# A change to a kernel

A Trainium2 kernel in raw Bass. Each change is traced through the code before it is run; then its result is given, and at the end why.

## The inputs

From the reference program:

~~~python
D_MODEL = 1024
BATCH = 1
SEQ = 1024
DEPTH = 1
GLA_HEADS = 4
GLA_KEY_DIM = D_MODEL // 2
GLA_VALUE_DIM = D_MODEL
GLA_HEAD_K = GLA_KEY_DIM // GLA_HEADS
GLA_HEAD_V = GLA_VALUE_DIM // GLA_HEADS
GATE_RANK = 16
GATE_NORMALIZER = 16.0
CHUNK = 64
POOL_GROUPS = 4
POOL_WIDTH = D_MODEL // 2
POOL_GROUP_W = POOL_WIDTH // POOL_GROUPS
POOL_OUT_GROUP_W = D_MODEL // POOL_GROUPS
POOL_WINDOWS = (2, 4, 8, 16)
N_BRANCHES = 2
D_FF = -(-8 * D_MODEL // (3 * 256)) * 256
IN_WIDTH = 2 * GLA_KEY_DIM + 2 * GLA_VALUE_DIM + 2 * GATE_RANK + POOL_WIDTH + N_BRANCHES * D_MODEL
EPS = 1e-6
ML_HEADS = 4
ML_QK = 64
ML_V = 128
ML_CONV = 4
ML_CHUNK = 64
MLA_HEADS = 8
MLA_NOPE = 64
MLA_ROPE = 32
MLA_V = 64
MLA_Q_RANK = 256
MLA_KV_RANK = 128
ROPE_THETA = 10000.0
Q_BLOCK = 128
D_FF_2 = 4 * D_MODEL
ML_WIDTH = ML_HEADS * ML_V
MLA_WIDTH = MLA_HEADS * MLA_V
MIX_WIDTH = ML_WIDTH + MLA_WIDTH
QK_COLS = 2 * ML_HEADS * ML_QK
GATE_COLS = 2 * ML_HEADS
_drawn_inputs = setup_inputs
def setup_inputs(seed=0):
    out = dict(first_inputs(seed))
    for name, value in second_inputs(seed + 1).items():
        if name != "x":
            out[name + "_2"] = value
    return out
def setup_inputs(seed=0):
    import zlib
    import numpy as np
    out = dict(_drawn_inputs(seed))
    spreads = {}
    factors = {'b_decay_fwd': 3.6,
     'b_decay_bwd': 3.493,
     'conv_b_2': 23.009,
     'q_norm_2': 6.955,
     'kv_norm_2': 4.3,
     'ml_head_norm_2': 8.0}
    for name, (base, spread) in spreads.items():
        noise = np.random.default_rng([zlib.crc32(name.encode()), seed]).standard_normal(out[name].shape)
        drawn = base * np.exp(spread * noise) if base else spread * noise
        out[name] = jnp.asarray(drawn.astype(out[name].dtype))
    for name, factor in factors.items():
        out[name] = (out[name] * factor).astype(out[name].dtype)
    return out
~~~

## The kernel

This version passes the check below. Parts that the changes do not touch are left out, as marked.

~~~python
import itertools
from contextlib import ExitStack
import concourse.bass as bass
from concourse import mybir
ALU = mybir.AluOpType
ACT = mybir.ActivationFunctionType
AX = mybir.AxisListType
F32 = mybir.dt.float32
F32R = mybir.dt.float32r
I32 = mybir.dt.int32
BF16 = mybir.dt.bfloat16
P = 128
D = 1024
T = 1024
KT = D // P
HALF = 512
EPS = 1e-6
GH = 4
C = T // P
# ... lines 20 to 22 left out
VEC_ROWS = [("norm_mix", 8), ("gla_norm", 8), ("pool_scale", 8), ("norm_ffn", 8), ("norm_final", 8),
            ("norm_pre_mix_2", 8), ("norm_post_mix_2", 8), ("norm_pre_mlp_2", 8),
            ("norm_post_mlp_2", 8), ("b_decay_fwd", 4), ("b_decay_bwd", 4), ("conv_w_2", 16),
            ("conv_b_2", 4), ("ml_head_norm_2", 4), ("q_norm_2", 2), ("kv_norm_2", 1)]
VEC = {}
NVEC = 0
for _name, _n in VEC_ROWS:
    VEC[_name] = NVEC
# ... lines 31 to 33 left out
U_IN = 0
# ... lines 35 to 61 left out
IN_OUTS = ("22", "11", "21", "12")
# ... lines 63 to 112 left out
    for first, versions, at, free in ((0, (1, 2, 3), [order.index(r) for r in range(7)], 7),
                                      (P2, (4, 5, 6, 7), [5, 1, 2, 0, 4, 3, 6], 7)):
# ... lines 115 to 152 left out
SEMS = ("in_sum in_hi in_lo in_product in_first in_post t_fresh t_gained "
        "p_norm pt_out w_hi w_split unit_done sq_done sq_added norm_sum norm_mean rstd_ready hi_ready lo_ready "
        "consts_ready vec_loaded vec_t xt_tr cols_ready xt_ev x_spilled gla_loaded "
        "qk_loaded v_loaded r_loaded wup_zero z_ready vt_ready sc_ready kdt_ready kv_ready "
        "o_ready o_sum o_stored z_log vtok_ready e_ready sc_fwd kdtok_ready osq_ready r_silu o_rstd o_hi "
        "rmask_ready z_min la_ready b_step dec_ready qk_weighted sc_tile state_step o_norm o_gate "
        "o_lo wpool_loaded u_loaded yb_ready gates_sig merged_hi pool_consts pool_step "
# ... lines 160 to 178 stand in the diff
         "latent_lo": ("in_lo", N_IN_SEQ),
         "q_copied": ("in_first", N_INP),
         "q_a": ("in_sum", 4 * N_INP),
         "mixm_hi": ("in_product", N_IN_SEQ),
         "mixa_hi": ("in_post", len(IN_POST)),
         "y_scaled": ("t_fresh", 4),
# ... lines 185 to 191 stand in the diff
X1_BACK = (("sc_fwd", 4), ("sc_tile", 4), ("vt_ready", 8), ("o_ready", 8))
N_HID1 = len(PAIRS1)
BEFORE2 = {"b_hi": 12, "b_lo": 12, "t_made": 17, "t_hi": 16, "t_lo": 16, "h_floor": 3 * N_HID1,
           "h_square": 4 * N_HID1, "h_mixed": 4 * N_HID1,
           "hid_stored": (32 * ((N_HID1 + 1) // 2), 32 * (N_HID1 // 2))}
def two_block_kernel(nc, A, out):
    ctx = ExitStack()
    def dram(name, shape):
        return nc.dram_tensor(name, shape, F32, kind="Internal").ap()
    x_in = A["x"][0]
    w_in = A["w_in"][0].rearrange("(k p) n -> p k n", p=P)
# ... lines 203 to 215 left out
    x_d = dram("x_feature_major", (D, T))
# ... lines 217 to 221 left out
    def tile_of(t, j, n=1):
        return t[j * P:(j + n) * P, :].rearrange("(k p) t -> p k t", p=P)
    with ctx:
        def sb(name, shape, dt=F32, c=ctx):
            return c.enter_context(nc.sbuf_tensor(name, shape, dt))
        S = {n: ctx.enter_context(nc.semaphore(n)) for n in SEMS}
        for n in PAIRED:
            S[n] = [ctx.enter_context(nc.semaphore(f"{n}{i}")) for i in range(2)]
# ... lines 230 to 233 left out
        def count(name, *v):
            if name in ("op_landed", "x1_back"):
                return S[name][v[0]], (OPERANDS if name == "op_landed" else X1_BACK)[v[0]][1] + v[1]
            if len(v) == 2:
                return S[name][v[0]], LATER_PAIRED[name][1][v[0]] + v[1]
            return S[name], LATER[name][1] + v[0]
        def count2(name, *v):
# ... lines 241 to 248 stand in the diff
        whi = sb("w_hi_t", [P, 2, KT * P], F32R)
        wlo = sb("w_lo_t", [P, 2, KT * P], F32R)
        stage = sb("stage", [P, 2, T])
        ssq = sb("ssq", [P, T])
        rstd = sb("rstd", [P, T])
        ident = sb("ident", [P, P])
# ... lines 255 to 257 left out
        cols = sb("cols", [P, NVEC])
        small = sb("small", [P, 64])
        emcol = sb("emcol", [P, 32])
        bytok = sb("bytok", [P, 6 * C])
        gg = sb("gg", [P, KT])
        sb("to_whole_lines", [P, 120])
        def col(name, k):
            return cols[:, VEC[name] + k:VEC[name] + k + 1]
# ... lines 266 to 269 left out
        with ExitStack() as s:
# ... lines 271 to 277 left out
            bt = sb("bt", [P, T], F32, s)
            kdtok = sb("kdtok", [P, C, P], F32, s)
# ... lines 280 to 288 stand in the diff
        s_m2 = ExitStack()
        m2hi = sb("m2hi", [P, KT, T], F32R, s_m2)
        m2lo = sb("m2lo", [P, KT, T], F32R, s_m2)
        with ExitStack() as s:
# ... lines 293 to 295 left out
        with ExitStack() as s:
# ... lines 297 to 306 left out
        def at(name, shape, kb, dt=F32):
            return nc.alloc_sbuf_tensor_at(name, shape, dt, offset=LEFT + int(kb * KB))
        LEFT = 16512
        R0 = 75.5
# ... lines 311 to 349 left out
        def load_unit(sp, u, src, nk=KT, parts=None):
# ... lines 351 to 375 left out
            pool.tensor_tensor(hi, r, ones[:, 0:1].to_broadcast([P, nk * P]), ALU.mult).then_inc(S["w_hi"], 1)
            pool.wait_ge(S["w_hi"], u.times(1, 1))
            pool.tensor_tensor(lo, r, hi.bitcast(F32), ALU.subtract).then_inc(S["w_split"], 1)
# ... lines 379 to 475 left out
        def scale_hi(act, k, src, g, hi):
            act.activation(hi[:, k, :], src, ACT.Copy, scale=g).then_inc(S["hi_ready"], 1)
        def scale_lo(dve, at, k, src, g, hi, lo):
            dve.wait_ge(S["hi_ready"], at + k + 1)
            dve.scalar_tensor_tensor(out=lo[:, k, :], in0=src, scalar=g, in1=hi[:, k, :].bitcast(F32),
                                     op0=ALU.mult, op1=ALU.subtract).then_inc(S["lo_ready"], 1)
        OPERAND = {"mix": 0, "mix2": 12}
# ... lines 483 to 489 left out
        def store_dve(dve, u, first, before, pair=None):
# ... lines 491 to 494 left out
            dve.tensor_tensor(stage[:, u.par, :], PS[u.par if pair is None else pair][:, :], rstd[:, :],
                              ALU.mult).then_inc(S["unit_out"][u.par], 1)
        def store_act(act, u, dst):
            act.wait_ge(S["unit_out"][u.par], u.nth())
            act.dma_start(dst, stage[:, u.par, :]).then_inc(S["stored"][u.par], 16)
# ... lines 500 to 504 left out
        def all_stored(eng, counts):
            for i in range(2):
                eng.wait_ge(S["stored"][i], counts[i])
        N_CONST = 7
        def start_pool(pool):
            pool.memset(ident[:, :], 0.0).then_inc(S["consts_ready"], 1)
# ... lines 511 to 514 left out
            pool.affine_select(out=ident[:, :], in_=ident[:, :], compare_op=ALU.not_equal, fill=1.0, base=0,
                               pattern=[[-1, P]], channel_multiplier=1).then_inc(S["consts_ready"], 1)
            pool.affine_select(out=maskb[:, :], in_=maskb[:, :], compare_op=ALU.is_gt, fill=0.0, base=0,
# ... lines 518 to 581 stand in the diff
            dve.wait_ge(S["norm_mean"], 2)
            dve.wait_ge(S["consts_ready"], N_CONST)
# ... lines 584 to 589 stand in the diff
        def lr_load(sp):
            sp.dma_start(raw_lr.rearrange("p (k c) -> p k c", k=KT), w_in[:, :, LR0:LR0 + 32])\
              .then_inc(S["lr_landed"], 16)
        def lr_split(pool):
# ... lines 594 to 620 stand in the diff
        def piece(k, j):
            return acc[:, k, j * HALF:(j + 1) * HALF]
        in_firsts = [piece(0, 1), piece(4, 1)]
        in_u2 = [piece(0, 0), piece(5, 0)]
        in_u3 = piece(4, 0)
        in_s1, in_s2, in_s3 = piece(2, 1), piece(3, 1), piece(5, 1)
        in_out = [dict(zip(IN_OUTS, (piece(2, 0), piece(3, 0), piece(1, 0), piece(1, 1)))),
                  dict(zip(IN_OUTS, (piece(6, 0), piece(7, 0), piece(7, 1), piece(6, 1))))]
        in_raw = [raw[:, :, :].rearrange("p i (k c) -> p i k c", k=KT),
# ... lines 630 to 647 left out
        def in_single_load(sp, i):
            u = Step(U_IN + 1 + i)
            c = IN_SINGLE[i]
            sp.dma_start(raw[:, i, :].rearrange("p (k c) -> p k c", k=KT), w_in[:, :, c * P:(c + 1) * P])\
              .then_inc(S["w_landed"][u.par], 16)
# ... lines 653 to 679 stand in the diff
            dve.wait_ge(S["unit_done"], u.c + 1)
            dve.wait_ge(S["rstd_ready"], NORM_AT["mix"] + 1)
            dve.wait_ge(S["t_fresh"], 3)
            dve.wait_ge(S["x_spilled"], 16)
            for b in range(2):
                ins = dve.tensor_tensor(in_out[0][IN_OUTS[2 * i + b]], PS[i][:, b * HALF:(b + 1) * HALF],
                                        rstd[:, b * HALF:(b + 1) * HALF], ALU.mult)
            ins.then_inc(S["unit_out"][u.par], 1)
        def in_single_store(sp, i):
            u = Step(U_IN + 1 + i)
            sp.wait_ge(S["unit_out"][u.par], u.nth())
            for b in range(2):
                sp.dma_start(proj[IN_SINGLE[i] * P:(IN_SINGLE[i] + 1) * P, b * HALF:(b + 1) * HALF],
                             in_out[0][IN_OUTS[2 * i + b]]).then_inc(S["stored"][0], 16)
        def in_pair_load(sp, p):
            if p < 2:
                sp.wait_ge(S["w_split"], U_IN + 2 + p)
            else:
                sp.wait_ge(S["in_lo"], IN_AT[p - 2, 6] + 1)
            for i, c in enumerate(IN_PAIRS[p]):
                sp.dma_start(in_raw[side(p)][:, i, :, :], w_in[:, :, c * P:(c + 1) * P])\
                  .then_inc(S["w_landed"][side(p)], 16)
        def in_store(sp, p, what):
            sp.wait_ge(S["in_post"], IN_POST[p, what if what == "11" else what + "s"])
            i, j = int(what[0]) - 1, int(what[1]) - 1
            c = IN_PAIRS[p][i]
# ... lines 706 to 715 stand in the diff
            for p in range(N_INP):
                if p + 2 < N_INP:
                    in_pair_load(sp, p + 2)
# ... lines 719 to 728 left out
                if p == IN_LAST - 1:
                    sp.wait_ge(S["stored"][0], IN_STORED)
                    sp.dma_start(gq, proj[0:P, :]).then_inc(S["qk_loaded"], 16)
                    sp.dma_start(gk, proj[4 * P:5 * P, :]).then_inc(S["qk_loaded"], 16)
        def in_sum(pool, p, which):
            a11, a12, a21, a22 = in_blocks(p)
            if which == 1:
# ... lines 736 to 741 stand in the diff
                if p:
# ... lines 743 to 754 left out
        def in_hi(act, m):
# ... lines 756 to 761 left out
            else:
                act.wait_ge(S["unit_done"], U_IN + 2 + m // 2)
# ... lines 764 to 777 left out
        def in_product(pe, m):
# ... lines 779 to 787 left out
            if m == 0:
                pe.wait_ge(S["rstd_ready"], NORM_AT["mix"] + 1)
                pe.wait_ge(S["unit_out"][0], 1)
            if (p, r) == (1, 0):
                pe.wait_ge(S["unit_out"][0], 2)
            pe.wait_ge(S["in_lo"], m + 1)
            if r in T_OF:
                pe.wait_ge(S["lo_ready"], KT + T_OF[r] + 1)
                hi, lo = thi[T_OF[r]], tlo[T_OF[r]]
            else:
                pe.wait_ge(S["lo_ready"], KT)
                hi, lo = [part(t, *{0: (0, 0), 4: (1, 0), 6: (1, 1)}[r]) for t in (h1hi, h1lo)]
            out = in_bank(p, r)
            opens = r in ((0, 1, 2, 3))
            for k in range(4):
                wh, wl = in_ring(whi, m)[:, k * P:(k + 1) * P], in_ring(wlo, m)[:, k * P:(k + 1) * P]
                for i, (w, x) in enumerate(((wh, hi), (wh, lo), (wl, hi))):
                    mm = pe.matmul(out, w, x[:, k, :], start=(opens and k == 0 and i == 0), stop=(k == 3 and i == 2),
# ... lines 806 to 814 stand in the diff
                    pe.wait_ge(S["unit_out"][0], 1)
# ... lines 816 to 818 left out
        def in_first(act, p):
            act.wait_ge(S["in_product"], IN_AT[p, 0] + 1)
            if p < 2:
                act.wait_ge(S["t_fresh"], p + 1)
                act.wait_ge(S["x_spilled"], 16)
# ... lines 824 to 826 left out
        def t_hi(act, i):
            if i == 0:
# ... lines 829 to 834 stand in the diff
            for k in range(4):
# ... lines 836 to 845 stand in the diff
            in_hi(act, 0)
            t_hi(act, 3)
# ... lines 848 to 850 left out
            for m in range(N_IN_SEQ):
                p, r = IN_SEQ[m]
                if r == 0:
                    in_first(act, p)
# ... lines 855 to 861 stand in the diff
            for k in range(4):
                ins = dve.scalar_tensor_tensor(out=t2[:, k, :], in0=part(acc, 1, 1)[:, k, :],
                                               scalar=col("norm_mix", 4 + k), in1=t1[:, k, :],
                                               op0=ALU.mult, op1=ALU.subtract)
            ins.then_inc(S["t_fresh"], 1)
        def t34_dve(dve, i):
            if i == 0:
                dve.wait_ge(S["t_fresh"], 2)
            else:
                dve.wait_ge(S["lo_ready"], KT + 2)
                dve.wait_ge(S["t_fresh"], 3)
            for k in range(4):
                ins = dve.scalar_tensor_tensor(out=(t3, t4)[i][:, k, :], in0=part(acc, i, 0)[:, k, :],
                                               scalar=col("norm_mix", 4 * i + k), in1=t2[:, k, :],
                                               op0=ALU.mult, op1=ALU.subtract)
            ins.then_inc(S["t_fresh"], 1)
        def t_lo(dve, i):
            dve.wait_ge(S["hi_ready"], KT + i + 1)
            dve.wait_ge(S["t_fresh"], max(2, i + 1))
# ... lines 881 to 887 stand in the diff
            r = {"u2": 1, "u3": 2, "22": 3, "11": 4, "21": 5, "12": 6}.get(what)
            if r is None:
                t, j = in_out[side(p)][what[:2]], int(what[1]) - 1
                dve.wait_ge(S["in_post"], IN_POST[p, what[:2]])
                ins = dve.tensor_tensor(t, t, rstd[:, j * HALF:(j + 1) * HALF], ALU.mult)
            else:
                dve.wait_ge(S["in_product"], IN_AT[p, r] + 1)
                if what in IN_OUTS and p:
                    dve.wait_ge(S["stored"][side(p)], 64 * ((p + 1) // 2))
                if what == "u2":
                    dve.wait_ge(S["in_first"], p + 1)
                    ins = dve.tensor_tensor(in_u2[side(p)], in_bank(p, 1), in_firsts[side(p)], ALU.add)
                elif what == "11":
                    ins = dve.tensor_tensor(in_out[side(p)]["11"], in_bank(p, 4), rstd[:, 0:HALF], ALU.mult)
                else:
                    dve.wait_ge(S["in_post"], IN_POST[p, "u3" if what == "22" else "u2"])
                    out = in_u3 if what == "u3" else in_out[side(p)][what]
# ... lines 905 to 920 stand in the diff
            t_lo(dve, 3)
# ... lines 922 to 955 left out
        def decay(pe, h, d):
            for b in range(2):
                mm = pe.matmul(decay_bank(h, d)[:, b * HALF:(b + 1) * HALF], wup[:, d, h * P:(h + 1) * P],
# ... lines 959 to 965 stand in the diff
            dve.wait_ge(S["rmask_ready"], 1)
            r3 = rmask.rearrange("p (c t) -> p c t", c=C)
            dve.memset(r3[:, :, 0:1], 0.0).then_inc(S["rmask_ready"], 1)
        def gate_min(dve, h, d):
# ... lines 970 to 975 left out
            dve.tensor_scalar(mn[:, :], decay_bank(h, d)[:, :], col("b_decay_bwd" if d else "b_decay_fwd", h), 0.0,
# ... lines 977 to 1447 left out
                dve.tensor_tensor(a, ya_bank(j)[:, :], a, ALU.mult).then_inc(S["unit_out"][u.par], 1)
# ... lines 1449 to 1468 left out
                        sp.dma_start(acc[:, 4 * i:4 * i + 4, :], tile_of(x_d, 4 * i, 4)).then_inc(S["x_back"][i], 16)
# ... lines 1470 to 1943 left out
                dve.scalar_tensor_tensor(out=acc[:, k, :], in0=acc[:, k, :], scalar=col("norm_final", k),
                                         in1=r1, op0=ALU.mult, op1=ALU.mult).then_inc(S["fin_done"], 1)
        def spill2_act(act):
            act.wait_ge(S["fin_done"], FIN0 + KT)
            act.dma_start(tile_of(x2_d, 0, KT), acc[:, :, :]).then_inc(S["x_spilled"], 16)
# ... lines 1949 to 1976 left out
                    sp.dma_start(cb[:, :, 3:3 + T], tile_of(proj2, 0, 4)).then_inc(S["conv_loaded"], 16)
# ... lines 1978 to 2099 left out
        RP = slice(64, 128)
# ... lines 2101 to 2183 left out
        def rows_dve(dve):
# ... lines 2185 to 2190 left out
            dve.tensor_tensor(by_tile(rrow[1])[:, 1:C, :], by_tile(rrow[0])[:, 1:C, :],
                              by_tile(mrow)[:, 0:C - 1, P - 1:P].to_broadcast([4, C - 1, P]), ALU.add)\
# ... lines 2193 to 2199 stand in the diff
            dve.tensor_scalar(cq[:, t, :], cb[:, t, 3:3 + T], col("conv_w_2", 12 + t), col("conv_b_2", t),
                              ALU.mult, ALU.add).then_inc(S["conv_step"], 1)
            for k in range(3):
                dve.wait_ge(S["conv_step"], 4 * t + k + 1)
                dve.scalar_tensor_tensor(out=cq[:, t, :], in0=cb[:, t, k:k + T],
                                         scalar=col("conv_w_2", 4 * k + t), in1=cq[:, t, :],
                                         op0=ALU.mult, op1=ALU.add).then_inc(S["conv_step"], 1)
        ROT, VTH = x4[:, 0, :], x4[:, 3, :]
# ... lines 2208 to 2236 left out
        def mla_act(act):
# ... lines 2238 to 2255 left out
            for n, (h, i) in enumerate(NQ):
                N = (i + 1) * P
                act.wait_ge(S["s_stat"], n + 1)
                act.activation(x4[:, n % 4, 0:N], x4[:, n % 4, 0:N], ACT.Exp, bias=sm(n, 0), scale=-1.0,
                               accum_out=sm(n, 1)).then_inc(S["p_ready"], 1)
# ... lines 2261 to 2307 left out
                dve.tensor_tensor(x4[RO, 1, :], q[SW, :], ROT[SW, :], ALU.mult).then_inc(S["unit_out"][uq.par], 1)
# ... lines 2309 to 2429 left out
        def mlstm_sp(sp):
# ... lines 2431 to 2439 left out
            sp.wait_ge(S["s_ready"], 48)
# ... lines 2441 to 2443 left out
            for h in range(4):
                sp.dma_start(vTm[h], proj2[(4 + h) * P:(5 + h) * P, :]).then_inc(S["mv_loaded"], 16)
            sp.wait_ge(S["pv_ready"], 64)
            for h in range(4):
# ... lines 2448 to 2450 left out
                sp.dma_start(omT[h], proj2[(8 + h) * P:(9 + h) * P, :]).then_inc(S["r_bc_loaded"][h], 16)
        def logs_act(act, h):
            act.wait_ge(*count("logs_summed", 2 * h + 2))
            act.activation(logs[h], logs[h], ACT.Exp).then_inc(S["logs_exp"], 1)
        def query_weights_act(act, a):
            act.wait_ge(S["qw_loaded"], 64)
            act.activation(qw_rows[a][:, P:T], qw_rows[a][:, P:T], ACT.Exp).then_inc(S["qw_exp"], 1)
        def turned_at(h):
            return PS[h]
        def vtok_act(act, h):
# ... lines 2461 to 2467 stand in the diff
                act.wait_ge(S["h_turned"], h - 1)
            for i, blocks in enumerate(BY_BANK):
# ... lines 2470 to 2472 left out
                bank = PS[2 + (3 * h + i + 1) // 2 % 2][:, (3 * h + i + 1) % 2 * HALF:(3 * h + i + 1) % 2 * HALF + n]
                act.activation(num[h % 2][:, blocks[0]:blocks[-1] + 1, :], bank.rearrange("p (c e) -> p c e", e=E1), ACT.Copy)\
                   .then_inc(S["num_copied"], 1)
        def num_square(act, h):
# ... lines 2477 to 2479 left out
            act.activation(hsq[h % 2], num[h % 2][:, :, 0:P], ACT.Square).then_inc(S["h_squared"], 1)
# ... lines 2481 to 2515 left out
        def mlstm_pool(pool):
# ... lines 2517 to 2523 stand in the diff
                pool.tensor_tensor(row, row, negm[:, :].rearrange("p (o t) -> p o t", o=1).to_broadcast([P, C, P]),
                                   ALU.add).then_inc(S["logs_summed"], 1)
            pool.wait_ge(S["s_ready"], 32)
            pool.wait_ge(*count("logs_summed", 8))
# ... lines 2528 to 2533 left out
            for h in range(4):
# ... lines 2535 to 2537 left out
                if h % 2 == 0:
                    pool.wait_ge(*count("qw_exp", h // 2 + 1))
                pool.tensor_tensor(qw[h][s, P:T], qw_rows[h // 2][s, P:T], q2[h // 2][s, P:T], ALU.mult)\
                    .then_inc(S["qw_made"], 1)
            pool.wait_ge(S["s_ready"], 64)
# ... lines 2543 to 2554 left out
        def states(dve, a):
            dve.wait_ge(*count("qw_exp", a + 1))
            for i in range(NU):
                m = a * NU + i
                dve.wait_ge(*count("u_made", min(3 * (m // 3) + 3, 2 * NU)))
                if i == 0:
                    ins = dve.tensor_copy(state[a][:, 0, :], u_place(m))
                else:
                    dve.wait_ge(S["c_made"], m)
                    t = (i + 1) * P - 1
                    ins = dve.scalar_tensor_tensor(out=state[a][:, i, :], in0=state[a][:, i - 1, :],
# ... lines 2566 to 2572 left out
        def roots(dve, h):
# ... lines 2574 to 2578 left out
            for step in range(HS):
                if step not in (0, 3):
                    dve.wait_ge(S["h_step"], HS * h + step)
                if step == 0:
                    ins = dve.scalar_tensor_tensor(out=v, in0=den, scalar=-1.0, in1=em, op0=ALU.mult, op1=ALU.max)
                if step == 1:
                    ins = dve.tensor_tensor(v, den, v, ALU.max)
                if step == 2:
                    ins = dve.scalar_tensor_tensor(out=v, in0=v, scalar=EPS, in1=v, op0=ALU.mult, op1=ALU.mult)
                if step == 3:
                    dve.wait_ge(*count("h_squared", h + 1))
                    ins = dve.tensor_reduce(ss, hsq[h % 2], AX.X, ALU.add)
# ... lines 2591 to 2725 left out
        HT = (slice(0, HALF), slice(HALF, T))
# ... lines 2727 to 2746 left out
                        sp.dma_start(xrh[t][:, :, :], tile_of(x2_d, 0, KT)[:, :, HT[t]]).then_inc(S["x_back"][t], 16)
# ... lines 2748 to 3606 left out
        def end_turn_block(pe, i):
# ... lines 3608 to 3611 left out
            for c in range(4):
                tr = pe.transpose(PS[b][:, (4 * h + c) * P:(4 * h + c + 1) * P],
# ... lines 3614 to 3642 left out
        def end_rows(dve, first, n):
            for c in range(first, first + n):
                dve.wait_ge(S["rstd_ready"], NORM_AT["post_mlp"] + 1 + c // 4)
# ... lines 3646 to 3652 stand in the diff
                                         op0=ALU.mult, op1=ALU.add).then_inc(S["out_row"], 1)
# ... lines 3654 to 3670 left out
        def end_sp(sp):
            for c in range(C):
# ... lines 3673 to 3679 stand in the diff
            wup_sp(sp)
# ... lines 3681 to 3711 left out
            f2_pool(pool)
# ... lines 3713 to 3719 stand in the diff
            wo_act(act)
# ... lines 3721 to 3729 left out
        def _(pe):
# ... lines 3731 to 3740 left out
            f2_pe(pe)
# ... lines 3742 to 3752 stand in the diff
            wo_dve(dve)
# ... lines 3754 to 3761 left out
OUTS = [((1, T, D), "float32")]
# ... lines 3763 to 3773 left out
def kernel(**inputs):
# ... lines 3775 to 3783 left out
    shape, dtype = OUTS[0]
# ... lines 3785 to 3788 left out
~~~

## The check

Each version is built for the chip and then run in the instruction-level simulator with its race detector on. The run must end, and the outputs must be finite and agree with the reference within bounds. A version can fail by a data race, a semaphore race, a deadlock, NaN or inf, wrong values, a read of memory that it has not written, or a refusal by the build. The simulator fills memory that was never written with NaN and refuses most reads of bytes that still belong to an earlier tile.

## Change 1, to the kernel above

~~~diff
--- before.py
+++ after.py
@@ -160,19 +160,20 @@
         "pooled_ready merged_lo yb_scaled merged_ready g_again h_times y_made fin_done "
         "mla_loaded  rope_sin kr_copied vh_tok p_ready  ang_step "
         " cs_moved lat_loaded side_sq lat_sum lat_mean lat_rstd lat_normed   q_rope rs_inv mixa_lo s_stat "
-        "vh_t s_ready pt_ready pv_ready gates_loaded conv_loaded mv_loaded "
+        "vh_t s_ready pt_ready pv_ready gates_loaded norm_row mv_loaded "
         "f_log mq_stored qk_back qw_loaded c_made "
         "conv_silu mv_tok om_sig num_copied  h_rstd h_scaled h_turned h_gated  ml_consts "
         "m_step g_step conv_step st_w h_step mixm_lo am_t mv_t st_ready ho_ready "
         " x_added out_t out_ev x3_turned x3_out lr_landed row_squared").split()
-PAIRED = ("x_loaded o_back gab_loaded  r_stored stored unit_out w_landed x_back x1_spilled").split()
+PAIRED = ("half_ready o_back gab_loaded  r_stored stored unit_out w_landed x_back x1_spilled").split()
 LATER = {"sw_sum": ("z_log", 24), "sw_hi": ("e_ready", 32), "sw_lo": ("state_step", 56),
          "s_product": ("kv_ready", 16), "s_first": ("kdtok_ready", 8), "s_post": ("qk_weighted", 32),
          "s_pre": ("b_step", 24), "b_hi": ("vtok_ready", 8), "b_lo": ("la_ready", 8), "t_made": ("dec_ready", 8),
          "t_hi": ("osq_ready", 8), "t_lo": ("z_min", 8), "h_floor": ("o_norm", 16), "h_square": ("gates_sig", 16),
          "h_mixed": ("o_gate", 16), "op_hi": ("o_hi", 8), "op_lo": ("o_lo", 8), "y_gained": ("sc_ready", 8),
          "out_row": ("kdt_ready", 8), "x3_squared": ("g_step", 4), "x3_summed": ("conv_step", 16),
-         "logs_summed": ("xt_tr", 16), "logs_exp": ("xt_ev", 16), "qw_exp": ("vec_t", 1),
+         "logs_summed": ("xt_tr", 8), "logs_exp": ("xt_ev", 8), "qw_exp": ("vec_t", 2),
+         "conv_loaded": ("norm_row", 18),
          "qw_zero": ("consts_ready", 7), "qw_made": ("f_log", 3), "ones_set": ("yb_ready", 8),
          "kt_turned": ("yb_scaled", 8), "kw_made": ("o_sum", 8), "u_made": ("lat_sum", 4),
          "latent_hi": ("in_hi", N_IN_SEQ),
@@ -185,7 +186,7 @@
          "h_squared": ("t_gained", 1),
          "x3_last_spilled": ("mv_loaded", 64)}
 LATER_PAIRED = {"sw_landed": ("gab_loaded", (128, 128)), "hid_stored": ("o_back", (80, 16)),
-                "x3_back": ("x_loaded", (16, 16)), "x3_spilled": ("x1_spilled", (64, 64))}
+                "x3_back": ("half_ready", (8, 8)), "x3_spilled": ("x1_spilled", (64, 64))}
 OPERANDS = (("r_loaded", 64), ("v_loaded", 64), ("qk_loaded", 128), ("o_stored", 96), ("u_loaded", 64),
             ("gla_loaded", 64), ("wpool_loaded", 16))
 ODD_HEADS = (("merged_hi", 8), ("merged_lo", 8))
@@ -241,8 +242,8 @@
             if len(v) == 2:
                 return count(name, v[0], BEFORE2[name][v[0]] + v[1])
             return count(name, BEFORE2[name] + v[0])
-        S["out_stored"] = [ctx.enter_context(nc.semaphore(f"out_stored{i}")) for i in range(4)]
-        S["r_bc_loaded"] = [ctx.enter_context(nc.semaphore(f"r_bc_loaded{i}")) for i in range(4)]
+        S["x_loaded"] = [ctx.enter_context(nc.semaphore(f"x_loaded{i}")) for i in range(C)]
+        S["out_stored"], S["r_bc_loaded"] = S["x_loaded"][:4], S["x_loaded"][4:]
         PS = [ctx.enter_context(nc.psum_tensor(f"ps{i}", [P, T], F32)) for i in range(4)]
         acc = sb("acc", [P, KT, T])
         raw = sb("w_raw", [P, 2, KT * P])
@@ -280,9 +281,6 @@
             kd = sb("kd", [P, T], F32, s)
             mn = sb("mn", [P, T], F32, s)
             wup = sb("wup", [64, 2, HALF], F32, s)
-            with ExitStack() as s2:
-                xin = sb("xin", [P, C, T], F32, s2)
-                vrow = sb("vrow", [P, P], F32, s2)
             with ExitStack() as s2:
                 h1hi = sb("h1hi", [P, KT, T], F32R, s2)
                 h1lo = sb("h1lo", [P, KT, T], F32R, s2)
@@ -518,64 +516,123 @@
                                pattern=[[-1, P]], channel_multiplier=1).then_inc(S["consts_ready"], 1)
             pool.affine_select(out=negm[:, :], in_=negm[:, :], compare_op=ALU.is_ge, fill=-BIG, base=0,
                                pattern=[[1, P]], channel_multiplier=-1).then_inc(S["consts_ready"], 1)
+        def load_x(sp, c):
+            sp.dma_start(xin[:, c, :], x_in[c * P:(c + 1) * P, :]).then_inc(S["x_loaded"][c], 16)
+        def vec_row(name):
+            v = A[name][0] if len(A[name].shape) > 1 else A[name]
+            if len(v.shape) == 2:
+                v = v.rearrange("a n -> (a n)")
+            return v.rearrange("(k p) -> k p", p=P)
         def start_sp(sp):
-            def load_x(h):
-                sp.dma_start(xin[:, 4 * h:4 * h + 4, :],
-                             x_in[4 * h * P:(4 * h + 4) * P, :].rearrange("(c p) d -> p c d", p=P))\
-                  .then_inc(S["x_loaded"][h], 16)
-            load_x(0)
-            load_x(1)
-            for name, n in VEC_ROWS:
-                v = A[name][0] if len(A[name].shape) > 1 else A[name]
-                if len(v.shape) == 2:
-                    v = v.rearrange("a n -> (a n)")
-                sp.dma_start(vrow[VEC[name]:VEC[name] + n, :], v.rearrange("(k p) -> k p", p=P))\
-                  .then_inc(S["vec_loaded"], 16)
+            for c in range(4):
+                load_x(sp, c)
+            in_single_load(sp, 0)
+            for c in range(4, C):
+                load_x(sp, c)
+            lr_load(sp)
+            in_single_load(sp, 1)
+            for name, n in VEC_ROWS[1:]:
+                sp.dma_start(vrow[VEC[name]:VEC[name] + n, :], vec_row(name)).then_inc(S["vec_loaded"], 16)
+            in_pair_load(sp, 0)
+            sp.wait_ge(S["xt_ev"], C)
+            sp.dma_start(tile_of(x_d, 0, KT), acc[:, :, :]).then_inc(S["x_spilled"], 16)
+        def turn_block(pe, c):
+            pe.wait_ge(S["x_loaded"][c], 16)
+            if c >= 2:
+                pe.wait_ge(S["xt_ev"], c - 1)
+            for k in range(KT):
+                tr = pe.transpose(PS[2 + c % 2][:, k * P:(k + 1) * P], xin[:, c, k * P:(k + 1) * P], ident[:, :])
+            tr.then_inc(S["xt_tr"], 1)
         def start_pe(pe):
             pe.wait_ge(S["consts_ready"], N_CONST)
-            for h in range(2):
-                pe.wait_ge(S["x_loaded"][h], 16)
-                for k in range(KT):
-                    n = h * KT + k
-                    if n >= 4:
-                        pe.wait_ge(S["xt_ev"], n - 3)
-                    bank = PS[n % 4 // 2][:, n % 2 * HALF:n % 2 * HALF + HALF]
-                    for c in range(4):
-                        tr = pe.transpose(bank[:, c * P:(c + 1) * P],
-                                          xin[:, 4 * h + c, k * P:(k + 1) * P], ident[:, :])
-                    tr.then_inc(S["xt_tr"], 1)
-                    if n == 2 * KT - 5:
-                        pe.wait_ge(S["vec_loaded"], 16 * len(VEC_ROWS))
-                        pe.transpose(PS[2][:, 0:NVEC], vrow[0:NVEC, :], ident[0:NVEC, 0:NVEC]).then_inc(S["vec_t"], 1)
+            pe.wait_ge(S["norm_row"], 16)
+            pe.transpose(PS[0][:, 0:KT], vrow[0:KT, :], ident[0:KT, 0:KT]).then_inc(S["vec_t"], 1)
+            for c in range(6):
+                turn_block(pe, c)
+        def turn_vectors(pe):
+            pe.wait_ge(S["vec_loaded"], 16 * (len(VEC_ROWS) - 1))
+            pe.wait_ge(S["xt_ev"], C)
+            pe.transpose(PS[2][:, 0:NVEC], vrow[0:NVEC, :], ident[0:NVEC, 0:NVEC]).then_inc(S["vec_t"], 1)
+        def copy_block(act, c):
+            act.wait_ge(S["xt_tr"], c + 1)
+            act.activation(acc[:, :, c * P:(c + 1) * P],
+                           PS[2 + c % 2][:, :].rearrange("p (k t) -> p k t", k=KT), ACT.Copy).then_inc(S["xt_ev"], 1)
         def start_act(act):
-            for h in range(2):
-                for k in range(KT):
-                    n = h * KT + k
-                    if n == 2 * KT - 4:
-                        act.wait_ge(S["vec_t"], 1)
-                        act.activation(cols[:, :], PS[2][:, 0:NVEC], ACT.Copy).then_inc(S["cols_ready"], 1)
-                    act.wait_ge(S["xt_tr"], n + 1)
-                    act.activation(acc[:, k, h * HALF:(h + 1) * HALF],
-                                   PS[n % 4 // 2][:, n % 2 * HALF:n % 2 * HALF + HALF], ACT.Copy)\
-                       .then_inc(S["xt_ev"], 1)
-            act.wait_ge(S["xt_ev"], 2 * KT)
-            act.dma_start(tile_of(x_d, 0, KT), acc[:, :, :]).then_inc(S["x_spilled"], 16)
+            act.dma_start(vrow[0:KT, :], vec_row("norm_mix")).then_inc(S["norm_row"], 16)
+            act.wait_ge(S["vec_t"], 1)
+            act.activation(cols[:, 0:KT], PS[0][:, 0:KT], ACT.Copy).then_inc(S["cols_ready"], 1)
+            for c in range(4):
+                copy_block(act, c)
+            act.wait_ge(S["xt_ev"], 4)
             act.wait_ge(S["cols_ready"], 1)
+            for k in range(KT):
+                half_hi(act, k, 0)
+                if k == 0:
+                    in_single_hi(act, 0)
+                if k % 2:
+                    copy_block(act, 4 + k // 2)
+            act.wait_ge(S["xt_ev"], C)
+            for k in range(KT):
+                half_hi(act, k, 1)
+            t1_gained(act)
+            in_single_hi(act, 1)
+            for c in (6, 7):
+                row_square_act(act, c)
+            t_hi(act, 0)
+            act.wait_ge(S["vec_t"], 2)
+            act.activation(cols[:, KT:NVEC], PS[2][:, KT:NVEC], ACT.Copy).then_inc(S["cols_ready"], 1)
+            act.wait_ge(S["cols_ready"], 2)
+        def start_dve(dve):
+            for c in range(4):
+                row_square(dve, c)
+            half_lo(dve, 0, 0)
+            in_single_lo(dve, 0)
+            for k in range(1, KT):
+                half_lo(dve, k, 0)
+                if k in (3, 5):
+                    row_square(dve, 4 + k // 5)
+            t1_dve(dve)
+            for k in range(KT):
+                half_lo(dve, k, 1)
         LR0 = 3072
         REST0 = LR0 + 32
         def part(t, i, j):
             return t[:, 4 * i:4 * i + 4, j * HALF:(j + 1) * HALF]
-        x_squares = at("x_squares", [P, C, T], R0 + 16)
-        raw_lr = at("w_raw_lr", [P, KT * 32], R0 + 8)
-        w_lr = whi[:, 0, 0:HALF].rearrange("p (k c) -> p k c", k=KT)
-        def row_squares(dve):
-            for c in range(C):
-                if c % 4 == 0:
-                    dve.wait_ge(S["x_loaded"][c // 4], 16)
-                dve.tensor_tensor_reduce(x_squares[:, c, :], xin[:, c, :], xin[:, c, :], 1.0, 0.0, ALU.mult,
-                                         ALU.add, bytok[:, c:c + 1]).then_inc(S["row_squared"], 1)
+        xin = at("xin", [P, C, T], R0 + 16)
+        squares = [at(f"x_squares{i}", [P, T], R0 + kb)[:, :] for i, kb in enumerate((0, 4, 8, 12, 56, 60))]
+        squares += [ssq[:, :], rstd[:, :]]
+        raw_lr = at("w_raw_lr", [P, KT * 32], R0 + 49)
+        w_lr = at("w_lr", [P, HALF], R0 + 50, F32R)[:, :].rearrange("p (k c) -> p k c", k=KT)
+        vrow = at("vrow", [P, P], R0 + 53)
+        def half_hi(act, k, b):
+            ins = act.activation(h1hi[:, k, b * HALF:(b + 1) * HALF], piece(k, b), ACT.Copy, scale=col("norm_mix", k))
+            if b == 0:
+                ins.then_inc(S["half_ready"][0], 1)
+            else:
+                ins.then_inc(S["hi_ready"], 1)
+        def half_lo(dve, k, b):
+            if b == 0:
+                dve.wait_ge(S["half_ready"][0], k + 1)
+            else:
+                dve.wait_ge(S["hi_ready"], k + 1)
+            half = slice(b * HALF, (b + 1) * HALF)
+            ins = dve.scalar_tensor_tensor(out=h1lo[:, k, half], in0=piece(k, b), scalar=col("norm_mix", k),
+                                           in1=h1hi[:, k, half].bitcast(F32), op0=ALU.mult, op1=ALU.subtract)
+            if b == 0:
+                ins.then_inc(S["half_ready"][1], 1)
+            else:
+                ins.then_inc(S["lo_ready"], 1)
+        def row_square(dve, c):
+            dve.wait_ge(S["x_loaded"][c], 16)
+            dve.tensor_tensor_reduce(squares[c], xin[:, c, :], xin[:, c, :], 1.0, 0.0, ALU.mult,
+                                     ALU.add, bytok[:, c:c + 1]).then_inc(S["row_squared"], 1)
+        def row_square_act(act, c):
+            act.wait_ge(S["x_loaded"][c], 16)
+            act.activation(squares[c], xin[:, c, :], ACT.Square, accum_out=bytok[:, c:c + 1])\
+               .then_inc(S["norm_row"], 1)
         def row_means(dve):
-            dve.wait_ge(S["row_squared"], C)
+            dve.wait_ge(S["row_squared"], 6)
+            dve.wait_ge(S["norm_row"], 18)
             dve.tensor_scalar(tok(0), tok(0), 1.0 / D, EPS, ALU.mult, ALU.add).then_inc(S["norm_mean"], 1)
             dve.wait_ge(S["norm_mean"], 1)
             dve.reciprocal(tok(0), tok(0)).then_inc(S["norm_mean"], 1)
@@ -584,6 +641,7 @@
             diagonal(dve, ssq[:, :], 0).then_inc(S["norm_mean"], 1)
         def row_spread(pe):
             pe.wait_ge(S["norm_mean"], 3)
+            pe.wait_ge(S["cols_ready"], 2)
             for b in range(2):
                 pe.matmul(PS[2][:, b * HALF:(b + 1) * HALF], ones[:, :], ssq[:, b * HALF:(b + 1) * HALF],
                           start=True, stop=True).then_inc(S["norm_sum"], 1)
@@ -594,27 +652,26 @@
             w = raw_lr.rearrange("p (k c) -> p k c", k=KT)
             pool.wait_ge(S["lr_landed"], 16)
             pool.tensor_tensor(w_lr[:, :, 0:32], w, ones[:, 0:KT].rearrange("p (k c) -> p k c", c=1)
-                               .to_broadcast([P, KT, 32]), ALU.mult).then_inc(S["w_hi"], 1)
-            pool.wait_ge(S["w_hi"], 1)
+                               .to_broadcast([P, KT, 32]), ALU.mult).then_inc(S["lr_landed"], 1)
+            pool.wait_ge(S["lr_landed"], 17)
             pool.tensor_tensor(w_lr[:, :, 32:64], w, w_lr[:, :, 0:32].bitcast(F32), ALU.subtract)\
-                .then_inc(S["w_split"], 1)
-        def lr_unit(pe):
-            pe.wait_ge(S["w_split"], 1)
+                .then_inc(S["lr_landed"], 1)
+        def operand_half(pe, k, b):
+            if b == 0:
+                pe.wait_ge(S["half_ready"][1], k + 1)
+            else:
+                pe.wait_ge(S["lo_ready"], k + 1)
+        def lr_half(pe, b):
+            pe.wait_ge(S["lr_landed"], 18)
+            pe.wait_ge(S["xt_ev"], C)
             for k in range(KT):
-                pe.wait_ge(S["lo_ready"], k + 1)
+                operand_half(pe, k, b)
                 for n, x in enumerate((h1hi, h1lo)):
-                    for b in range(2):
-                        mm = pe.matmul(PS[3][0:64, b * HALF:(b + 1) * HALF], w_lr[:, k, :],
-                                       x[:, k, b * HALF:(b + 1) * HALF], start=(k == 0 and n == 0),
-                                       stop=(k == KT - 1 and n == 1))
-            mm.then_inc(S["unit_done"], 1)
-        def first_operands_act(act):
-            for k in range(KT):
-                act.wait_ge(S["row_squared"], k + 1)
-                scale_hi(act, k, acc[:, k, :], col("norm_mix", k), h1hi)
-        def first_operands_dve(dve):
-            for k in range(KT):
-                scale_lo(dve, OPERAND["mix"], k, acc[:, k, :], col("norm_mix", k), h1hi, h1lo)
+                    mm = pe.matmul(PS[3][0:64, b * HALF:(b + 1) * HALF], w_lr[:, k, :],
+                                   x[:, k, b * HALF:(b + 1) * HALF], start=(k == 0 and n == 0),
+                                   stop=(k == KT - 1 and n == 1))
+            if b:
+                mm.then_inc(S["unit_done"], 1)
         T_OF = {3: 0, 1: 1, 2: 2, 5: 3}
         thi, tlo = ophi[:4], oplo[:4]
         t1, t2, t3, t4 = fresh[0], fresh[3], fresh[2], fresh[3]
@@ -653,27 +710,35 @@
         def in_single_hi(act, i):
             u = Step(U_IN + 1 + i)
             act.wait_ge(S["w_landed"][u.par], LANDED[u.c] if i == 0 else 16)
-            act.wait_ge(S["w_split"], u.c)
-            if i:
-                act.wait_ge(S["unit_done"], U_IN + 1)
-            act.activation(whi[:, u.par, :], raw[:, i, :], ACT.Copy).then_inc(S["w_hi"], 1)
+            act.activation(whi[:, u.par, :], raw[:, i, :], ACT.Copy).then_inc(S["w_hi"], 2 - i)
         def in_single_lo(dve, i):
             u = Step(U_IN + 1 + i)
             dve.wait_ge(S["w_hi"], u.c + 1)
             dve.tensor_tensor(wlo[:, u.par, :], raw[:, i, :], whi[:, u.par, :].bitcast(F32), ALU.subtract)\
-               .then_inc(S["w_split"], 1)
-        def in_single(pe, i):
+               .then_inc(S["w_split"], 2 - i)
+        def single_tile(pe, i, k, halves):
             u = Step(U_IN + 1 + i)
-            pe.wait_ge(S["w_split"], u.c + 1)
-            pe.wait_ge(S["lo_ready"], KT)
+            wh, wl = [t[:, u.par, k * P:(k + 1) * P] for t in (whi, wlo)]
+            for n, (w, x) in enumerate(((wh, h1hi), (wh, h1lo), (wl, h1hi))):
+                for b in halves:
+                    mm = pe.matmul(PS[i][:, b * HALF:(b + 1) * HALF], w, x[:, k, b * HALF:(b + 1) * HALF],
+                                   start=(k == 0 and n == 0), stop=(k == KT - 1 and n == 2))
+            return mm
+        def single_half(pe, b):
+            pe.wait_ge(S["w_split"], U_IN + 2)
             for k in range(KT):
-                if (i, k) == (0, 3):
+                operand_half(pe, k, b)
+                mm = single_tile(pe, 0, k, (b,))
+                if b == 0 and k in (3, 5):
+                    turn_block(pe, 6 + k // 5)
+            if b:
+                mm.then_inc(S["unit_done"], 1)
+        def single_second(pe):
+            pe.wait_ge(S["w_split"], U_IN + 3)
+            for k in range(KT):
+                if k == 1:
                     row_spread(pe)
-                wh, wl = [t[:, u.par, k * P:(k + 1) * P] for t in (whi, wlo)]
-                for n, (w, x) in enumerate(((wh, h1hi), (wh, h1lo), (wl, h1hi))):
-                    for b in range(2):
-                        mm = pe.matmul(PS[i][:, b * HALF:(b + 1) * HALF], w, x[:, k, b * HALF:(b + 1) * HALF],
-                                       start=(k == 0 and n == 0), stop=(k == KT - 1 and n == 2))
+                mm = single_tile(pe, 1, k, (0, 1))
             mm.then_inc(S["unit_done"], 1)
         def in_single_out(dve, i):
             u = Step(U_IN + 1 + i)
@@ -706,10 +771,6 @@
             sp.dma_start(proj[c * P:(c + 1) * P, j * HALF:(j + 1) * HALF], in_out[side(p)][what])\
               .then_inc(S["stored"][side(p)], 16)
         def in_sp(sp):
-            lr_load(sp)
-            in_single_load(sp, 0)
-            in_single_load(sp, 1)
-            in_pair_load(sp, 0)
             in_pair_load(sp, 1)
             in_single_store(sp, 0)
             in_single_store(sp, 1)
@@ -736,6 +797,8 @@
                 pool.wait_ge(*in_landed(p))
                 if p:
                     pool.wait_ge(S["in_lo"], IN_AT[p - 1, 3] + 1)
+                else:
+                    pool.wait_ge(S["lo_ready"], KT)
                 pool.tensor_tensor(in_s1, a21, a22, ALU.add).then_inc(S["in_sum"], 1)
             elif which == 2:
                 pool.wait_ge(S["in_sum"], IN_SUM[p, 1])
@@ -806,9 +869,12 @@
                                    skip_group_check=not opens)
             mm.then_inc(S["in_product"], 1)
         def in_pe(pe):
-            lr_unit(pe)
-            in_single(pe, 0)
-            in_single(pe, 1)
+            single_half(pe, 0)
+            lr_half(pe, 0)
+            single_half(pe, 1)
+            turn_vectors(pe)
+            lr_half(pe, 1)
+            single_second(pe)
             for m in range(N_IN_SEQ):
                 if m == IN_AT[IN_LAST, 3]:
                     pe.wait_ge(S["gla_loaded"], 64)
@@ -829,6 +895,8 @@
                 act.wait_ge(S["t_gained"], 1)
             else:
                 act.wait_ge(S["t_fresh"], i + 1)
+            if i == 3:
+                act.wait_ge(S["unit_done"], U_IN + 2)
             act.activation(thi[i][:, :, :], (t1, t2, t3, t4)[i][:, :, :], ACT.Copy).then_inc(S["hi_ready"], 1)
         def t1_gained(act):
             act.wait_ge(S["t_fresh"], 1)
@@ -836,10 +904,6 @@
                 ins = act.activation(t1[:, k, :], t1[:, k, :], ACT.Copy, scale=col("norm_mix", k))
             ins.then_inc(S["t_gained"], 1)
         def in_act(act):
-            in_single_hi(act, 0)
-            t1_gained(act)
-            t_hi(act, 0)
-            in_single_hi(act, 1)
             norm_root(act, "mix", rstd[:, :])
             t_hi(act, 1)
             t_hi(act, 2)
@@ -855,7 +919,8 @@
                 if m + 4 < N_IN_SEQ:
                     in_hi(act, m + 4)
         def t1_dve(dve):
-            dve.wait_ge(S["w_split"], 1)
+            dve.wait_ge(S["xt_ev"], C)
+            dve.wait_ge(S["row_squared"], 6)
             dve.tensor_tensor(t1[:, :, :], part(acc, 0, 1), part(acc, 0, 0), ALU.subtract).then_inc(S["t_fresh"], 1)
         def t2_dve(dve):
             dve.wait_ge(S["t_gained"], 1)
@@ -881,7 +946,7 @@
             dve.tensor_tensor(tlo[i][:, :, :], (t1, t2, t3, t4)[i][:, :, :], thi[i][:, :, :].bitcast(F32),
                               ALU.subtract).then_inc(S["lo_ready"], 1)
         def lr_dve(dve):
-            dve.wait_ge(S["unit_done"], U_IN + 1)
+            dve.wait_ge(S["unit_done"], U_IN + 2)
             dve.wait_ge(S["rstd_ready"], NORM_AT["mix"] + 1)
             dve.tensor_tensor(lrT, PS[3][0:64, :], rstd[0:64, :], ALU.mult).then_inc(S["unit_out"][0], 1)
         def in_post(dve, p, what):
@@ -905,16 +970,18 @@
                     ins = dve.tensor_tensor(out, in_bank(p, r), in_u3 if what == "22" else in_u2[side(p)], ALU.add)
             ins.then_inc(S["in_post"], 1)
         def in_dve(dve):
-            in_single_lo(dve, 0)
-            t1_dve(dve)
+            t2_dve(dve)
+            in_single_lo(dve, 1)
             row_means(dve)
-            t2_dve(dve)
             t_lo(dve, 0)
-            in_single_lo(dve, 1)
             t34_dve(dve, 0)
             t_lo(dve, 1)
             lr_dve(dve)
             in_single_out(dve, 0)
+            dve.wait_ge(S["cols_ready"], 2)
+            dve.tensor_tensor(gg[:, :], cols[:, VEC["norm_final"]:VEC["norm_final"] + KT],
+                              cols[:, VEC["norm_pre_mix_2"]:VEC["norm_pre_mix_2"] + KT], ALU.mult)\
+               .then_inc(S["cols_ready"], 1)
             t34_dve(dve, 1)
             t_lo(dve, 2)
             in_lo(dve, 0)
@@ -959,7 +1026,7 @@
                                lrT[:, b * HALF:(b + 1) * HALF], start=True, stop=True)
             mm.then_inc(S["z_ready"], 1)
         def scan_mask(dve):
-            dve.wait_ge(S["cols_ready"], 1)
+            dve.wait_ge(S["cols_ready"], 2)
             dve.wait_ge(S["x_spilled"], 16)
             dve.wait_ge(S["in_post"], IN_POST[IN_LAST, "22"])
             dve.memset(rmask, 1.0).then_inc(S["rmask_ready"], 1)
@@ -2193,7 +2260,7 @@
                .then_inc(S["g_step"], 1)
         def conv_dve(dve, t):
             dve.wait_ge(S["ml_consts"], 1)
-            dve.wait_ge(S["conv_loaded"], 16)
+            dve.wait_ge(*count("conv_loaded", 16))
             dve.wait_ge(S["am_t"], 1)
             for i in range(2):
                 dve.wait_ge(S["r_stored"][i], 16)
@@ -2461,7 +2528,7 @@
             act.wait_ge(S["mv_t"], h + 1)
             act.activation(vtok2[:, h, :, 0:P], by_tile(turned_at(h)), ACT.Copy).then_inc(S["mv_tok"], 1)
         def gate_act(act, h):
-            act.wait_ge(S["r_bc_loaded"][h], 32)
+            act.wait_ge(S["r_bc_loaded"][h], 16 + 32)
             act.activation(omT[h], omT[h], ACT.Sigmoid).then_inc(S["om_sig"], 1)
         def num_copy(act, h):
             if h >= 2:
@@ -2517,7 +2584,7 @@
             pool.wait_ge(S["side_sq"], 3)
             for h in range(4):
                 row = by_tile(logs[h])
-                pool.wait_ge(S["r_bc_loaded"][h], 16)
+                pool.wait_ge(S["r_bc_loaded"][h], 16 + 16)
                 pool.tensor_tensor(row, row, acol[:, h:32:4].rearrange("p (c o) -> p c o", o=1).to_broadcast([P, C, P]),
                                    ALU.add).then_inc(S["logs_summed"], 1)
                 pool.wait_ge(*count("logs_summed", 2 * h + 1))
@@ -3646,7 +3713,7 @@
                 dve.wait_ge(S["out_ev"], 9 + c // 4)
                 dve.wait_ge(*count("x3_back", c // 4, 16))
                 if c >= 4:
-                    dve.wait_ge(S["out_stored"][c % 4], 16)
+                    dve.wait_ge(S["out_stored"][c % 4], 16 + 16)
                 dve.scalar_tensor_tensor(out=orow[:, c % 4, :].rearrange("p (k d) -> p k d", k=KT),
                                          in0=ytok[:, :, c, :], scalar=bytok[:, c:c + 1],
                                          in1=x3t[:, c, :].rearrange("p (k d) -> p k d", k=KT),
@@ -3673,7 +3740,7 @@
                 sp.wait_ge(*count("out_row", c + 1))
                 sp.dma_start(out[0, c * P:(c + 1) * P, :], orow[:, c % 4, :]).then_inc(S["out_stored"][c % 4], 16)
             for i in range(4):
-                sp.wait_ge(S["out_stored"][i], 16 * C // 4)
+                sp.wait_ge(S["out_stored"][i], 16 + 16 * C // 4)
         @block.sync
         def _(sp):
             start_sp(sp)
@@ -3713,7 +3780,6 @@
         @block.scalar
         def _(act):
             start_act(act)
-            first_operands_act(act)
             in_act(act)
             gla_act(act)
             merge_act(act)
@@ -3742,11 +3808,7 @@
             end_pe(pe)
         @block.vector
         def _(dve):
-            row_squares(dve)
-            first_operands_dve(dve)
-            dve.tensor_tensor(gg[:, :], cols[:, VEC["norm_final"]:VEC["norm_final"] + KT],
-                              cols[:, VEC["norm_pre_mix_2"]:VEC["norm_pre_mix_2"] + KT], ALU.mult)\
-               .then_inc(S["cols_ready"], 1)
+            start_dve(dve)
             in_dve(dve)
             gla_dve(dve)
             merge_dve(dve)
~~~

### Trace

1. Hunks in order.
- Semaphores: `norm_row` replaces `conv_loaded`, and `half_ready` pairs replace `x_loaded`. Bases change for `xt_tr`, `xt_ev`, `vec_t`, `norm_row`, `half_ready`.
- `x_loaded` becomes eight semaphores, shared with `out_stored` and `r_bc_loaded`.
- `xin` and `vrow` leave the scope and are placed by `at`, as are six 4 KiB `squares`, `raw_lr` and `w_lr`; `ssq` and `rstd` are the last two squares.
- Start: x is loaded and turned in token blocks through PS[2] and PS[3]; `norm_mix` is turned first through PS[0].
- The first operand is made in halves; single 0 and lr become half products.
- `w_hi`, `w_split`, `unit_done`, `lr_landed`, `cols_ready` are recounted. `t1`, `t2`, `gg` and the spill move. Later waits gain 16.

2. Reused semaphores. `xt_tr` and `xt_ev` receive one per block, 8 each, matching bases 8. `vec_t` receives two transposes, base 2. `half_ready[0]` receives eight `half_hi` increments and `half_ready[1]` eight `half_lo`, base (8, 8). `norm_row` receives 16 from the DMA and two from `row_square_act`: 18, as `conv_loaded` states. The ACT increments follow `act.wait_ge(S["vec_t"], 1)`, which follows PE's wait on 16, so no mixture can meet 16 early. `conv_dve` waits for 34.

3. Shared `x_loaded`. Entries 0..3 carry 16 and then two output stores: the end waits 16 + 32 = 48, and reuse of `orow` waits 32. Entries 4..7 wait 32 and 48 for two later loads. The arithmetic agrees.

4. Weight counts. `in_single_hi(0)` adds 2 to `w_hi` and `in_single_hi(1)` adds 1; `in_single_lo` waits 2, then 3. `w_split` goes 2, then 3, which `single_half`, `single_second` and `in_pair_load` (2, 3) expect. The Trainium skill describes compute increments of 1; an increment of 2 on a compute instruction is a small build risk that the printed lines do not decide.

5. `unit_done`. `single_half(1)` gives 1, `lr_half(1)` 2, `single_second` 3. `lr_dve` waits 2; `in_single_out(0)` waits `u.c + 1` = 2, which implies single 0, because matmuls complete in program order. `in_hi` at m = 0 also waits 2, so the slot of single 0 is free. The dropped `unit_done` wait in `in_single_hi` protected `w_lr` in `whi[:, 0]`; `w_lr` no longer lives there.

6. Can the start deadlock? PE turns blocks 0..5, needing copies of blocks up to 3. ACT copies 0..3, makes `half_hi(0,0)` and single 0's high part, then copies 4 at k = 1 and 5 at k = 3. PE needs `half_ready[1]` = 4 before `turn_block(6)`; DVE's `half_lo(3,0)` needs only `half_hi(3,0)`. ACT waits for block 6 at k = 5. Block 7 comes after PE's k = 5, which needs `half_hi(5,0)`, already issued before ACT's copy of 6. ACT takes it at k = 7. `lr_half(0)` then waits `xt_ev` 8. No cycle appears.

7. Later start. DVE's `t1_dve` needs `xt_ev` 8 and its own six row squares. ACT's second halves precede `t1_gained`, which waits `t_fresh` 1; DVE then does its second low halves. PE's `single_half(1)` follows `lo_ready` 1..8. `turn_vectors` needs 15 loads × 16 = 240. ACT's second column copy gives `cols_ready` 2, which `row_spread` awaits; `row_means` runs after `in_single_lo(1)`, for which ACT has already issued. SP's spill waits only on `xt_ev` 8. The graph progresses.

8. PSUM. PS[0][:, 0:8] is read by ACT before `half_hi`, and the first single matmul waits on that chain through DVE. A turned block c waits `xt_ev` c − 1, the copy of c − 2 from the same tensor. `lr_half` writes PS[3] after all eight copies. `turn_vectors` writes PS[2] after the same wait, and `row_spread` overwrites it only after `pe.wait_ge(S["cols_ready"], 2)`. Each 512-column half is a separate bank, so `start` in the second half leaves the first half's sum alone. These closures are explicit.

9. Is `vrow` complete when turned? ACT loads rows 0..7, SP rows 8..106. The first transpose waits `norm_row` 16, the second also 240 on `vec_loaded`. Only written rows are read.

10. Placement. Relative to R0: squares 0..16, `xin` 16..48, `raw_lr` 49..50, `w_lr` 50..52, `vrow` 53..53.5, squares 56..64. Does this touch `wup` or `h1hi`? Part of the scope is left out. At R0 = 75.5 KiB, 64 KiB of operands fit below 207.875 KiB only with an operand start up to about 68. A start of 68 would place `kd` and `mn` at 56..64 and `wup` at 64..68. A start of 64 would put `wup` at 60. The numbers allow the former; the hidden lines do not prove it.

11. Reuse by the t tiles. `t1` waits `row_squared` 6 and all turns. `t_hi(0)` follows ACT's own rows 6 and 7. `t_hi(3)` gained a wait for lr and the vector turn. Could `t2`, moved before `row_means`, overwrite xin rows 6 and 7 while ACT squares them? Its visible wait is `t_gained`, issued earlier than those squares. Only the hidden address of `fresh[3]` decides this; it stays the riskiest write.

12. `acc` as scratch. Pool's `in_s1` is `piece(2, 1)`, read by `t1` and the second halves. The new `pool.wait_ge(S["lo_ready"], KT)` comes from DVE instructions issued after `t1`, and DVE is a strict FIFO. The spill's ordering with Pool rests on unseen lines; outputs by DVE keep their `x_spilled` wait.

13. Norm values. Columns 0..5 of `bytok` come from DVE and 6..7 from ACT's accumulator; `row_means` waits 6 and 18. `ssq` and `rstd` squares are dead before `diagonal` and `norm_root`, by that same wait. `gg` now waits for 2 and raises 3; `scan_mask` waits 2 before `b_decay` columns are used.

14. Forecast: no printed line yields a fault. The riskiest accesses are `t2` against rows 6 and 7 and the squares against scoped tiles, both decided by hidden addresses. For the visible part, `norm_row` 18 and `row_squared` 6 close the early reads, so a pass is forecast, with a data race as the main alternative.

Verdict before the run: it passes the check (chance of passing: 75 in 100).

### Result

The version passed the check. It also gave the right result on a Trainium2 chip.

## Why change 1 passed

A near version failed with a data race:

~~~text
RaceCondition: Single-core race (core 0)
WRITE(cols) without proper synchronization with prior op READ(cols) which is DVE instruction #31, but this WRITE is only synchronized with DVE instructions through #30.
Prior Instruction I-20266 : DVE TensorScalarPtr wait:S[t_gained]>=1 out=[dt.float32@op_raw3_68_set:[[2048, 128], [1, 512]]] in=[dt.float32@acc_set+4608:[[8192, 128], [1, 512]], dt.float32@cols_set+4:[[107, 128], [1, 1]], dt.float32@op_raw0_65_set:[[2048, 128], [1, 512]]] op0=AluOpType.mult reverse0=False op1=AluOpType.subtract reverse1=False apply_transpose=False is_tensor_scalar_addr=False is_scalar_tensor_tensor=True is_tensor_tensor_scan=False negate_second_output=False 
[cut]
~~~

From that version to this one:

~~~diff
--- before.py
+++ after.py
@@ -581,5 +581,5 @@
             t_hi(act, 0)
             act.wait_ge(S["vec_t"], 2)
-            act.activation(cols[:, :], PS[2][:, 0:NVEC], ACT.Copy).then_inc(S["cols_ready"], 1)
+            act.activation(cols[:, KT:NVEC], PS[2][:, KT:NVEC], ACT.Copy).then_inc(S["cols_ready"], 1)
             act.wait_ge(S["cols_ready"], 2)
         def start_dve(dve):
~~~

The easiest break was the second write of `cols`. `t2_dve` reads `col("norm_mix", 4 + k)`, columns 4 to 7, after waiting only for `t_gained`. ACT raises `t_gained` in `t1_gained`, then goes on to the copy from PS[2], which waits only for `vec_t` 2. Nothing makes that copy wait for `t2_dve`.

In the near version the copy wrote `cols[:, :]`. The message names the pair's read: a DVE instruction waiting `S[t_gained]>=1`, reading `acc_set+4608` and `cols_set+4`. This is the first trip of `t2_dve`, since `part(acc, 1, 1)` starts at 4 × 1024 + 512 = 4608 and the scalar is column 4. The write is the full-width copy: it is the only line that the diff changes, and with the narrower copy the race is gone. It was ordered only through DVE #30, likely the last `half_lo`: `single_half(1)` waits for `lo_ready` 8 before `turn_vectors`.

The present line `cols[:, KT:NVEC]` writes columns 8 to 106. Columns 0 to 7 were written once, from PS[0], before any `half_hi`, so late `norm_mix` readers share no bytes with the second copy. Readers of later columns wait for it: `gg` and `scan_mask` wait for `cols_ready` 2.

The deciding rule, from the message and the code, is that a write must be ordered after every earlier read of the same bytes, or touch other bytes.

The trace in hindsight. The forecast was right. 

No step compared the second column copy's range with the columns that `t2_dve` reads. Step 7 treats that copy only as a producer of `cols_ready` 2, and step 13 checks only readers of the later columns, so the real risk was never closed.

Steps 10 and 11 rested on left-out scope lines and the address of `fresh[3]`. The pass shows no reported conflict in the simulator for the placed tiles or for `t2` against rows 6 and 7. It also shows that the build accepts the `w_hi` and `w_split` increments of 2 doubted in step 4, and that the spill in step 12 raised no race.

To carry over. When a table that was filled once is filled in two parts, compare the column range of the late write with every reader that waits only for the first part. A repeated write of the early columns needs an order after those reads, even where it stores the same values.
